# A change to a kernel

A Trainium2 kernel in Tile. Each change is traced through the code before it is run; then its result is given, and at the end why.

## The inputs

From the reference program:

~~~python
D_MODEL = 1024
BATCH = 1
SEQ = 256
DEPTH = 2
N_A = DEPTH // 2
N_B = DEPTH - N_A
CONV_WIDTH = 31
N_HEADS = 8
HEAD_DIM = 64
V_DIM = 2 * HEAD_DIM
QK_WIDTH = 2 * N_HEADS * HEAD_DIM
V_WIDTH = N_HEADS * V_DIM
N_BUCKETS = 32
MAX_DISTANCE = 128
Q_BLOCK = 128
N_EXPERTS = 16
N_GROUPS = 4
EXPERTS_PER_GROUP = N_EXPERTS // N_GROUPS
TOP_K = 2
D_EXPERT = 512
ALPHA = (2.0 * DEPTH) ** 0.25
BETA = (8.0 * DEPTH) ** -0.25
LN_EPS = 1e-5
DEPTH_2 = 1
N_META = 16
SSD_HEAD_DIM = 64
SSD_INNER = D_MODEL
SSD_HEADS = SSD_INNER // SSD_HEAD_DIM
SSD_GROUPS = 2
SSD_STATE = 128
SSD_CONV = 4
CHUNK = 128
SB_HEAD_DIM = 64
SB_WIDTH = D_MODEL
SB_HEADS = SB_WIDTH // SB_HEAD_DIM
MIX_WIDTH = SSD_INNER + SB_WIDTH
D_FF = 256 * ((8 * D_MODEL // 3 + 255) // 256)
FFN_CONV = 3
EPS = 1e-6
XBC_WIDTH = SSD_INNER + 2 * SSD_GROUPS * SSD_STATE
OFF_Z = 0
OFF_XBC = OFF_Z + SSD_INNER
OFF_DT = OFF_XBC + XBC_WIDTH
OFF_Q = OFF_DT + SSD_HEADS
OFF_K = OFF_Q + SB_WIDTH
OFF_V = OFF_K + SB_WIDTH
def setup_inputs(seed=0):
    out = dict(first_inputs(seed))
    for name, value in second_inputs(seed + 1).items():
        if name != "x":
            out[name + "_2"] = value
    return out
def setup_inputs(seed=0):
    import zlib
    import numpy as np
    out = dict(_drawn_inputs(seed))
    spreads = {}
    factors = {'b_subln_g': 2.852, 'ssd_conv_b_2': 6.832, 'ffn_conv_b_2': 8.0}
    for name, (base, spread) in spreads.items():
        noise = np.random.default_rng([zlib.crc32(name.encode()), seed]).standard_normal(out[name].shape)
        drawn = base * np.exp(spread * noise) if base else spread * noise
        out[name] = __import__('jax').numpy.asarray(drawn.astype(out[name].dtype))
    for name, factor in factors.items():
        out[name] = (out[name] * factor).astype(out[name].dtype)
    return out
~~~

## The kernel

This version passes the check below. Parts that the changes do not touch are left out, as marked.

~~~python
import math
from contextlib import ExitStack
import ml_dtypes
import numpy as np
import concourse.bass as bass
import concourse.tile as tile
from concourse import mybir
F32 = mybir.dt.float32
FR = mybir.dt.float32r
BF16 = mybir.dt.bfloat16
I32 = mybir.dt.int32
AF = mybir.ActivationFunctionType
ALU = mybir.AluOpType
AX = mybir.AxisListType
P = 128
D = 1024
KT = D // P
T = 256
TB = T // P
# ... lines 20 to 24 left out
NE = 16
NG = 4
EG = 4
DE = 512
# ... lines 29 to 47 left out
TAPS = 4
# ... lines 49 to 55 left out
NM = L - M0
COLS = {
    "a": [("b_pw1", 16), ("w_dw", KT * CW), ("b_dw", KT), ("a_g", KT), ("a_b", KT)],
    "m": [("subln_g", 1), ("mix_g0", KT), ("mix_b0", KT), ("ffn_g0", KT), ("ffn_b0", KT), ("mix_g1", KT), ("mix_b1", KT),
          ("router_w", KT * NE), ("groups", NE)],
# ... lines 61 to 63 left out
COL_AT = {}
# ... lines 65 to 69 left out
ROWS = [("b_pw2", D), ("mix_g0", D), ("mix_b0", D), ("ffn_g0", D), ("ffn_b0", D), ("mix_g1", D), ("mix_b1", D),
        ("ffn_post", D), ("router_b", NE), ("dt_bias", 16), ("a_log", 16), ("lam", 256)]
ROW_AT = {}
# ... lines 73 to 77 left out
def shape_constants():
# ... lines 79 to 82 left out
    return {
        "m": {"ident": np.eye(P), "iota": np.broadcast_to(1 + np.arange(CAP), (P, CAP)), "tie": np.broadcast_to(tie.reshape(1, 16), (P, 16))},
        "mb": {"before": i[:, None] < i[None, :], "ones_b": np.ones((P, P))},
        "e": {"tri": i[:, None] <= i[None, :], "mean": np.full((P, P), 1.0 / D), "ntri": -(i[:, None] >= i[None, :]).astype(np.float32),
# ... lines 87 to 105 left out
CST, CST_AT = {}, {}
# ... lines 107 to 115 left out
def pack(I):
# ... lines 117 to 120 left out
    a["xT"] = x.T.reshape(KT, P, T).transpose(1, 0, 2)
# ... lines 122 to 145 left out
    c["router_w"] = g["router_w"].reshape(KT, P, NE).transpose(1, 0, 2).reshape(P, -1)
    c["groups"] = (np.arange(P)[:, None] % 32 == np.arange(NE)[None, :]).astype(np.float32)
# ... lines 148 to 175 left out
    for l in range(DEPTH):
        us = []
        for p in range(NE // 2):
            for nm in ("moe_w_gate", "moe_w_up", "moe_w_down"):
                ua = [units_q(g[nm][l][2 * p + s]) for s in range(2)]
                for h in range(2):
                    for c in (slice(0, 1024), slice(1024, 2048)):
# ... lines 183 to 185 left out
    a["wk"] = units_p(g["w_kv"][:, :D], order)
    a["wq"] = units_p(g["b_w_q"][0], order)
    a["wv"] = np.concatenate([units_q(g["w_kv"][:, D + 512 * h:D + 512 * (h + 1)]) for h in range(2)])
# ... lines 189 to 195 left out
    a["wout"] = np.concatenate([units_p(wo2[D:], range(KT)), units_p(wo2[:D], range(KT))])
# ... lines 197 to 199 left out
class Net:
    LAG = LAGS[0]
    def __init__(self, tc, I, out, dbg=None):
        self.tc = tc
        self.nc = tc.nc
        self.I = I
# ... lines 206 to 209 left out
        self.live = []
# ... lines 211 to 215 left out
        self.held = {}
# ... lines 217 to 222 left out
        self.held[name] = pool.tile(list(src.shape), BF16 if name[-1] == "b" else F32, name=name)
        dma(self.held[name], src)
    def col(self, name, j=0, n=1):
        g, at = COL_AT[name]
        return self.held[f"cols_{g}"][:, at + j:at + j + n]
    def cst(self, name):
        g, at, n = CST_AT[name]
        return self.held[f"cst_{g}"][:, at:at + n]
    def row(self, name, pool, tag, late=False):
        at, n = ROW_AT[name]
        t = pool.tile([P, n], F32, tag=tag, name=f"row_{name}")
        src = self.I["rows"]
        (self.load if late else self.nc.scalar.dma_start)(t, bass.AP(tensor=src.tensor, offset=src.offset + at, ap=[[0, P], [1, n]]))
# ... lines 236 to 238 left out
    def bank(self, name):
        return self.ps.tile([P, 512], F32, tag="ps", name=name)
    def pool(self, ctx, name, bufs, side="right", **k):
        return ctx.enter_context(self.tc.tile_pool(name=name, bufs=bufs, side=side, reuse_waits="tile", **k))
    def order(self, phases):
        plan = []
        add = lambda nm, *ix: plan.extend((nm, i) for i in ix)
# ... lines 246 to 253 left out
        if "D" in phases:
# ... lines 255 to 295 left out
    def after(self, ins, prev):
        self.tc.add_manual_dep(ins.ins, prev.ins.name, mybir.DependencyInfo(mybir.DependencyClass.NoSync, mybir.DependencyReason.DATA), reason="order")
        return ins
    def expect(self, label, prev, engines=(mybir.EngineType.PE,)):
# ... lines 300 to 302 left out
        self.tc.add_manual_dep(hint, prev.ins.name, mybir.DependencyInfo(mybir.DependencyClass.NoSync, mybir.DependencyReason.DATA), reason="order")
# ... lines 304 to 307 left out
    def warm(self, n):
        pw = self.bank("warm")
        for _ in range(n):
            m = self.nc.tensor.matmul(pw, self.warm_b, self.warm_b[:, 0:1].to_broadcast([P, 512]), start=True, stop=True)
            self.tc.keep_in_program_order(m)
    def split_half(self, w, s, lo=None, pin=None):
        nc = self.nc
        w = w[s]
        h = self.wsp.tile([P, 1024], FR, tag="wh", name="wh")
        l = self.wsp.tile([P, 1024], FR, tag="wl", name="wl")
# ... lines 318 to 322 left out
        if lo == "both":
            for eng, c in ((nc.vector, slice(0, 512)), (nc.gpsimd, slice(512, 1024))):
                eng.tensor_tensor(l[:, c], w[:, c], h[:, c].bitcast(F32), ALU.subtract)
        else:
            eng.tensor_tensor(l, w, h.bitcast(F32), ALU.subtract)
# ... lines 328 to 368 left out
    def normalize(self, src, dst, name, table=None):
        nc = self.nc
        mv = self.tiny.tile([P, TB, 2], F32, tag="bnmv", name=f"mv_{name}")
        for tb in range(TB):
# ... lines 373 to 383 left out
        for tb in range(TB):
            c = slice(tb, tb + 1)
            nc.vector.tensor_scalar(dst[tb][:, :512], src[tb][0], mv[:, tb, 0:1], r[:, c], op0=ALU.subtract, op1=ALU.mult)
# ... lines 387 to 389 left out
    def to_fm(self, src, evac, name):
        nc = self.nc
        for i in range(KT // 2):
            bank = self.bank(f"fm_{name}{i}").rearrange("p (j t) -> p j t", j=2)
            for tb in range(TB):
                for j in range(2):
                    nc.tensor.transpose(bank[:, j, tb * P:(tb + 1) * P], src[tb][:, (2 * i + j) * P:(2 * i + j + 1) * P], self.ident)
# ... lines 397 to 401 left out
    def build(self, phases="ABCDE"):
        tc, nc = self.tc, self.nc
        self.order(phases)
        with ExitStack() as ctx:
# ... lines 406 to 416 left out
            self.yy = self.pool(cy, "yy", 1)
# ... lines 418 to 443 left out
            if "D" in phases:
# ... lines 445 to 459 left out
    def inject(self, name):
        xs = [self.act.tile([P, D], F32, tag=f"xacc{tb}", name=f"inj_{name}{tb}") for tb in range(TB)]
        for tb in range(TB):
# ... lines 463 to 467 left out
    def first_loads(self, between=lambda: None):
        nc = self.nc
        if self.plan and self.plan[0][0] == "pw1":
            for q in range(4):
                nc.sync.dma_start(self.xT[:, 2 * q:2 * q + 2], self.I["xT"][:, 2 * q:2 * q + 2])
# ... lines 473 to 477 left out
        self.ident = self.cst("ident")
        self.rbias = self.row("router_b", self.const, "router_b")
    def rel_bias(self, pool):
# ... lines 481 to 490 left out
        nc.scalar.dma_start(self.vecd, vec.unsqueeze(1).to_broadcast([NH, P, 384]))
    def open_a(self, late, early):
# ... lines 493 to 498 left out
        self.xT = self.pe1.tile([P, KT, T], F32, tag="big0", name="xT")
    def phase_a(self, late, early, c3):
        nc = self.nc
        a, a2, e1, e2, e4 = self.pl, self.pl2, self.pe1, self.pe2, self.pe4
        xT = self.xT
        PADW = CW - 1
        xh = a.tile([P, KT, T], FR, tag="ah", name="xh")
        xl = a.tile([P, KT, T], FR, tag="al", name="xl")
# ... lines 507 to 512 left out
        for q in range(4):
            s = slice(2 * q, 2 * q + 2)
            if q in XH_ACT:
                nc.scalar.activation(xh[:, s], xT[:, s], AF.Copy)
            else:
                nc.vector.tensor_copy(xh[:, s], xT[:, s])
            nc.vector.tensor_tensor(xl[:, s], xT[:, s], xh[:, s].bitcast(F32), ALU.subtract)
# ... lines 520 to 525 left out
        AT = [0] + [CONV_SHARED + i * CW for i in range(NPE - 1)]
        hph = e1.tile([P, NPE, PADW + T], FR, name="hph")
        hpl = e1.tile([P, NPE, PADW + T], FR, name="hpl")
        NW = AT[-1] + CW
        wch = e1.tile([P, NW], FR, name="wch")
        wcl = e1.tile([P, NW], F32, name="wcl")
        for at, j, n in ((0, CONV_PE[0], CONV_SHARED), (CONV_SHARED, CONV_PE[1], NW - CONV_SHARED)):
            taps = self.col("w_dw", j * CW, n)
            nc.gpsimd.tensor_copy(wch[:, at:at + n], taps)
            nc.gpsimd.tensor_tensor(wcl[:, at:at + n], taps, wch[:, at:at + n].bitcast(F32), ALU.subtract)
        def diags():
            n = 0
            for i in range(NPE):
                for k in range(0, taps_of(i), TAPS):
                    t = e4.tile([P, 2, TAPS, P], FR, tag="dg", name=f"dg{i}_{k}")
                    at, m = AT[i] + k, min(TAPS, taps_of(i) - k)
                    for s, w in enumerate((wch.bitcast(F32), wcl)):
                        if n < DIAGS or n % 2:
                            for q in range(m):
                                d = nc.scalar.activation(t[:, s, q], self.ident, AF.Copy, scale=w[:, at + q:at + q + 1])
                                if n == 0 and s == 0 and q == 0:
                                    self.tc.keep_in_program_order(d)
                        else:
                            nc.gpsimd.tensor_tensor(t[:, s, :m], self.ident.unsqueeze(1).to_broadcast([P, m, P]),
                                                    w[:, at:at + m].unsqueeze(2).to_broadcast([P, m, P]), ALU.mult)
                    n += 1
                    yield t
        def split_h(j):
            i = CONV_PE.index(j)
            nc.scalar.activation(hph[:, i], hp[:, j], AF.Copy)
            nc.gpsimd.tensor_tensor(hpl[:, i], hp[:, j], hph[:, i].bitcast(F32), ALU.subtract)
# ... lines 557 to 566 left out
        res = [self.act.tile([P, D], F32, tag=f"xacc{tb}", name=f"res{tb}") for tb in range(TB)]
        n = [self.act.tile([P, D], F32, tag=f"x{tb}", name=f"n{tb}") for tb in range(TB)]
        for j in range(KT):
# ... lines 570 to 581 left out
            sg = e2.tile([P, T], F32, tag="sg", name=f"sg{j}")
            nc.scalar.activation(sg, pb[:, 0], AF.Sigmoid, bias=self.col("b_pw1", KT + j))
            nc.vector.scalar_tensor_tensor(hp[:, j, PADW:], pb[:, 1], self.col("b_pw1", j), sg, op0=ALU.add, op1=ALU.mult)
# ... lines 585 to 587 left out
        bp2 = self.row("b_pw2", self.yy, "yl", late=True)
        for tb in range(TB):
            self.load(res[tb], self.I["x"][tb * P:(tb + 1) * P])
        for i, j in enumerate(CONV_PE):
            pc = self.bank(f"cv{j}")[:, :T]
            n_taps = taps_of(i)
            for c in range(0, n_taps, TAPS):
                t = dg.pop(0) if dg else next(dgs)
                for k in range(c, min(c + TAPS, n_taps)):
                    s = slice(k, k + T)
# ... lines 598 to 605 left out
        for tb in range(TB):
            halves.append([self.bank(f"ty{tb}{h}") for h in range(2)])
            for j in range(KT):
                nc.tensor.transpose(halves[tb][j // 4][:, j % 4 * P:(j % 4 + 1) * P], y[:, j, tb * P:(tb + 1) * P], self.ident)
        self.warm(W["a"])
        self.normalize(halves, n, "a", AF.Silu)
# ... lines 612 to 614 left out
        sh = a.tile([P, KT, T], FR, tag="ah", name="sh")
        sl = a.tile([P, KT, T], FR, tag="al", name="sl")
        def evac(j, pt):
            s = a2.tile([P, T], F32, tag="sil", name=f"sil{j}")
            nc.scalar.activation(s, pt, AF.Silu, bias=self.col("a_b", j), scale=self.col("a_g", j))
            nc.vector.tensor_copy(sh[:, j], s)
            nc.vector.tensor_tensor(sl[:, j], s, sh[:, j].bitcast(F32), ALU.subtract)
        self.to_fm(n, evac, "s")
        for tb in range(TB):
# ... lines 624 to 633 left out
    def proj_q(self, nm, units, ah, al, done, pp=None, lo=None):
        pp = pp or [[self.bank(f"{nm}_{tb}{nh}") for nh in range(2)] for tb in range(TB)]
        k0 = 0
        for u in units:
            w = self.unit(nm, u)
            hl = {}
            steps = [(kk, tb, nh) for kk in range(2) for tb in range(TB) for nh in range(2)]
            if u == KT // 2 - 1:
                steps.sort(key=lambda x: x[1:])
            for kk, tb, nh in steps:
# ... lines 644 to 648 left out
                s = slice(nh * 512, nh * 512 + 512)
                t = slice(tb * P, tb * P + P)
# ... lines 651 to 654 left out
    def mix_rows(self, l, late=True):
        return [self.row(f"mix_{c}{l}", self.yy, t, late) for c, t in (("g", "yh"), ("b", "yl"))]
    def moe(self, l, n, gname, bname, last_rings, rows):
        nc = self.nc
        with ExitStack() as ctx:
            b1 = self.pool(ctx, f"mb1_{l}", 1)
            b2 = self.pool(ctx, f"mb2_{l}", 2)
            self.LAG = LAGS[1]
            self.retire = {r: f"moe{l}" for r in last_rings}
            xacc = n
            xnh, xnl = [], []
            for tb in range(TB):
                xnh.append(self.act.tile([P, D], FR, tag=f"x{tb}", name=f"nh_{l}{tb}"))
                xnl.append(b1.tile([P, D], FR, tag=f"nl{tb}", name=f"nl_{l}{tb}"))
                nc.scalar.activation(xnh[tb], n[tb], AF.Copy)
            g_row, b_row = rows
            x1T = b1.tile([P, KT, T], F32, tag="xe", name=f"x1T{l}")
            def evac(j, pt):
                d = x1T[:, j]
                if j // 2 % 2 == 0:
                    nc.vector.tensor_scalar(d, pt, self.col(gname, j), self.col(bname, j), op0=ALU.mult, op1=ALU.add)
                else:
                    nc.scalar.activation(d, pt, AF.Identity, bias=self.col(bname, j), scale=self.col(gname, j))
            self.to_fm(n, evac, f"x1T{l}")
            lg = self.bank(f"lg{l}")
            for k in range(KT):
                r = slice(32 * (k % 4), 32 * (k % 4) + 32)
                nc.tensor.matmul(lg[r, :T], self.col("router_w", NE * k, 32), x1T[:, k], start=k < 4, stop=k >= 4)
            lgs = b1.tile([P, T], F32, tag="h", name=f"lgs{l}")
            nc.scalar.activation(lgs, lg[:, :T], AF.Copy)
            pa = self.bank(f"aff{l}")
            for tb in range(TB):
                nc.tensor.matmul(pa[:, tb * NE:(tb + 1) * NE], lgs[:, tb * P:(tb + 1) * P], self.col("groups", 0, NE), start=True, stop=True)
            aff = b1.tile([P, TB, NE], F32, name=f"affs{l}")
            nc.scalar.activation(aff, pa[:, :TB * NE].rearrange("p (t e) -> p t e", t=TB), AF.Sigmoid)
# ... lines 690 to 696 stand in the diff
                for tb in range(TB):
# ... lines 698 to 706 stand in the diff
                        c = slice(j * P, (j + 1) * P)
                        for tb in range(TB):
                            sel = st[:, tb].rearrange("p e s -> p (e s)")
                            i0 = nc.tensor.matmul(px[:, k], xnh[tb][:, c], sel, start=tb == 0, stop=False)
                            if g:
                                self.after(i0, self.upped)
                            nc.tensor.matmul(px[:, k], xnl[tb][:, c], sel, start=False, stop=tb == TB - 1)
                        if k:
                            nc.scalar.activation(xe[:, j], px[:, k], AF.Identity, bias=self.col(bname, j), scale=self.col(gname, j))
                        else:
# ... lines 717 to 733 stand in the diff
                self.upped = nc.tensor.matmul(ps[64:128], b, rb, start=first, stop=last)
            def both(i, k):
                return [w.rearrange("p (k n) -> p k n", k=k) for w in self.unit(f"moe{l}", i)]
            def up(p, q, xe, name):
                ps = self.bank(f"{name}{l}{p}")
                for h in range(2):
                    for s in range(2):
                        wa, wb = both(12 * p + 4 * q + 2 * h + s, 2)
                        for kk in range(2):
                            k = 4 * h + 2 * s + kk
                            o = P * (p % 2)
                            col2(ps, xe[:, k, o:o + 64], xe[:, k, o + 64:o + 128], wa[:, kk], wb[:, kk], k == 0, k == KT - 1)
                return ps
            def combine(yh, yl, sT, p, last=None, tbs=range(TB)):
                pin = (lambda ins: self.after(ins, self.upped)) if last and p < 7 or tbs == [0] else lambda ins: None
                for tb in tbs:
                    for nh in range(2):
                        pc = last[tb][nh] if last else self.bank(f"pc{l}{p}{tb}{nh}")
                        s = slice(nh * 512, nh * 512 + 512)
                        pin(nc.tensor.matmul(pc, sT[:, tb], yh[:, s], start=not last, stop=False))
                        pin(nc.tensor.matmul(pc, sT[:, tb], yl[:, s], start=False, stop=not last or p == 7))
# ... lines 755 to 762 stand in the diff
                self.after(nc.vector.scalar_tensor_tensor(xacc[tb], n[tb], ALPHA, g_row, op0=ALU.mult, op1=ALU.mult), self.taken)
                nc.vector.scalar_tensor_tensor(xacc[tb], b_row, ALPHA, xacc[tb], op0=ALU.mult, op1=ALU.add)
            prev = sums = None
            def split(tb, high, low, eng):
                xh, xl = [self.act.tile([P, D], FR, tag=t, name=f"x{c}_{l}{tb}") for c, t in (("h", high), ("l", low))]
                nc.scalar.activation(xh, xacc[tb], AF.Copy)
                eng.tensor_tensor(xl, xacc[tb], xh.bitcast(F32), ALU.subtract)
                return xh, xl
            def residual(tb, xh, xl):
                for nh in range(2):
                    s = slice(nh * 512, (nh + 1) * 512)
                    nc.tensor.matmul(sums[tb][nh], identr, xh[:, s], start=True, stop=False)
                    nc.tensor.matmul(sums[tb][nh], identr, xl[:, s], start=False, stop=False)
            for p in range(8):
                if p == 7:
                    parts = split(0, "x0", "x1", nc.gpsimd)
                pg = up(p, 0, xe, "pg")
                if p == 7:
# ... lines 781 to 806 stand in the diff
                for k in range(4):
                    nc.tensor.transpose(pt[:, k], h[:, k * P:(k + 1) * P], self.ident)
# ... lines 809 to 816 stand in the diff
                    for kk in range(2):
                        wa, wb = both(12 * p + 8 + 2 * hh + kk, 1)
                        k = 2 * hh + kk
                        for nh in range(2):
                            s = slice(nh * 512, nh * 512 + 512)
                            col2(py[nh], hT[:, k, 0:64], hT[:, k, 64:128], wa[:, 0, s], wb[:, 0, s], k == 0, k == 3)
                yh = self.yy.tile([P, D], FR, tag="yh", name=f"yh{l}{p}")
                yl = self.yy.tile([P, D], FR, tag="yl", name=f"yl{l}{p}")
                for nh in range(2):
                    s = slice(nh * 512, nh * 512 + 512)
                    nc.scalar.activation(yh[:, s], py[nh], AF.Copy, scale=gc)
                    nc.vector.scalar_tensor_tensor(yl[:, s], py[nh], gc, yh[:, s].bitcast(F32), op0=ALU.mult, op1=ALU.subtract)
                prev = (yh, yl, sT, p)
            combine(*prev, sums)
            if f"y{2 * l + 1}0" in self.dbg:
                for tb in range(TB):
                    t = self.act.tile([P, D], F32, tag=f"xacc{tb}", name=f"d_{l}{tb}")
                    for nh in range(2):
                        nc.vector.tensor_copy(t[:, nh * 512:(nh + 1) * 512], sums[tb][nh])
                    self.dump(f"y{2 * l + 1}{tb}", t)
        self.LAG = LAGS[0]
        return [self.act.tile([P, D], F32, tag=f"xacc{tb}", name=f"y_{l}{tb}") for tb in range(TB)], sums
    def rank(self, pool, v, n, name):
        nc = self.nc
        g = v.shape[1]
        vi = v.unsqueeze(2).to_broadcast([P, g, n, n])
        vj = v.unsqueeze(3).to_broadcast([P, g, n, n])
        tie = self.cst("tie").rearrange("p (j i) -> p j i", j=4)[:, :n, :n].unsqueeze(1).to_broadcast([P, g, n, n])
        d = pool.tile([P, g, n, n], F32, tag="h", name=f"rkd_{name}")
        nc.vector.tensor_tensor(d, vi, vj, ALU.subtract)
        nc.vector.tensor_tensor(d, d, tie, ALU.is_ge)
        rk = pool.tile([P, g, n], F32, tag=f"rk{g}", name=f"rk_{name}")
        nc.vector.tensor_reduce(rk, d, AX.X, ALU.add)
        return rk
    def route(self, l, b1, aff):
        nc = self.nc
        t1 = lambda name, shape, dt=F32, tag=None: b1.tile(shape, dt, tag=tag or name, name=f"{name}{l}")
        sel = t1("sel", [P, TB * NG, EG])
        nc.vector.tensor_tensor(sel.rearrange("p (t g) e -> p t (g e)", t=TB), aff, self.rbias.unsqueeze(1).to_broadcast([P, TB, NE]), ALU.add)
        rk = self.rank(b1, sel, EG, f"e{l}")
        top = t1("top", [P, TB * NG, EG])
        nc.vector.scalar_tensor_tensor(sel, rk, 1.5, sel, op0=ALU.is_lt, op1=ALU.mult)
        gs = t1("gs", [P, TB, NG])
        nc.vector.tensor_reduce(gs.rearrange("p t g -> p (t g)"), sel, AX.X, ALU.add)
        nc.vector.tensor_scalar(top, rk, 1.5, None, op0=ALU.is_lt)
        rg = self.rank(b1, gs, NG, f"g{l}")
        mask = t1("mask", [P, TB, NE], tag="sel")
        maskb = t1("maskb", [P, TB, NE], BF16)
        for m in (maskb, mask):
            nc.vector.scalar_tensor_tensor(m.rearrange("p t (g e) -> p (t g) e", g=NG), rg.rearrange("p t g -> p (t g)").unsqueeze(2).to_broadcast([P, TB * NG, EG]),
                                           0.5, top, op0=ALU.is_lt, op1=ALU.mult)
        pp = self.bank(f"pos{l}")
        nc.tensor.matmul(pp[:, 0:16], self.cst("before"), maskb[:, 0], start=True, stop=True)
        nc.tensor.matmul(pp[:, 16:32], self.cst("ones_b"), maskb[:, 0], start=True, stop=False)
        nc.tensor.matmul(pp[:, 16:32], self.cst("before"), maskb[:, 1], start=False, stop=True)
        nc.tensor.matmul(pp[:, 32:48], self.cst("ones_b"), maskb[:, 0], start=True, stop=False)
        nc.tensor.matmul(pp[:, 32:48], self.cst("ones_b"), maskb[:, 1], start=False, stop=True)
        nmf = t1("nmf", [P, 1])
        nc.vector.tensor_reduce(nmf, pp[:, 32:48], AX.X, ALU.max)
        nmax = t1("nmax", [P, 1], I32)
        nc.vector.tensor_copy(nmax, nmf)
        posm = t1("posm", [P, TB, NE])
        nc.vector.scalar_tensor_tensor(posm, pp[:, 0:32].rearrange("p (t e) -> p t e", t=TB), 1.0, mask, op0=ALU.add, op1=ALU.mult)
        self.warm(W["pos"][l])
        gates = t1("gates", [P, TB, NE])
        nc.vector.tensor_tensor(gates, aff, mask, ALU.mult)
        gsum = t1("gsum", [P, TB])
        nc.vector.tensor_reduce(gsum, gates, AX.X, ALU.add)
        nc.vector.reciprocal(gsum, gsum)
        nc.vector.tensor_tensor(gates, gates, gsum.unsqueeze(2).to_broadcast([P, TB, NE]), ALU.mult)
        return posm, nmax, gates
    def overflow(self, l, b1, xnh, xnl, identr, gname, bname, posm, gates, nmax, xacc):
        nc, tc = self.nc, self.tc
        units = self.I[f"moe{l}"]
        def chunk(p, i, kk):
            i, kk = i - i % 2 + kk // 2, i % 2 * 2 + kk % 2
            w = self.yy.tile([P, D], F32, tag="yl", name="ovw")[:, :512]
            nc.sync.dma_start(w, units[bass.ds(p * 12 + i, 1), :, kk * 512:(kk + 1) * 512].rearrange("o p n -> p (o n)"))
            return w
        count = nc.values_load(nmax[0:1, 0:1], min_val=0, max_val=T)
        with tc.If(count > CAP, label=f"over{l}"):
# ... lines 898 to 904 stand in the diff
                        j = 4 * h + k
                        c = slice(j * P, (j + 1) * P)
                        nc.tensor.matmul(pt[:, k], xnh[tb][:, c], identr, start=True, stop=False)
                        nc.tensor.matmul(pt[:, k], xnl[tb][:, c], identr, start=False, stop=True)
                        nc.vector.tensor_scalar(xT[:, j], pt[:, k], self.col(gname, j), self.col(bname, j), op0=ALU.mult, op1=ALU.add)
                with tc.For_i(0, NE // 2) as p:
                    for s in range(2):
                        pq = []
                        for q in range(2):
                            ps = self.bank(f"ov{q}")
                            for k in range(KT):
                                nc.tensor.matmul(ps, xT[:, k], chunk(p, 4 * q + 2 * (k // 4) + s, k % 4), start=k == 0, stop=k == KT - 1)
                            pq.append(ps)
                        hh = self.yy.tile([P, 2, DE], F32, tag="yh", name="ovh")
                        h, hT = hh[:, 0], hh[:, 1].rearrange("p (k s) -> p k s", k=4)
                        nc.scalar.activation(h, pq[0], AF.Silu)
                        nc.vector.tensor_tensor(h, h, pq[1], ALU.mult)
                        pt = self.bank("ovt").rearrange("p (k s) -> p k s", k=4)
                        for k in range(4):
                            nc.tensor.transpose(pt[:, k], h[:, k * P:(k + 1) * P], self.ident)
                        nc.vector.tensor_copy(hT, pt)
                        for nh in range(2):
                            ps = self.bank("ovy")
                            for k in range(4):
                                nc.tensor.matmul(ps, hT[:, k], chunk(p, 8 + 2 * (k // 2) + s, 2 * (k % 2) + nh), start=k == 0, stop=k == 3)
                            x = xacc[tb][:, nh * 512:(nh + 1) * 512]
                            nc.vector.scalar_tensor_tensor(x, ps, gov[:, tb, s:s + 1], x, op0=ALU.mult, op1=ALU.add)
                    sh = b1.tile([P, NE - 2], F32, tag="sel", name="ovsh")
                    nc.vector.tensor_copy(sh, gov[:, tb, 2:])
                    nc.vector.tensor_copy(gov[:, tb, :NE - 2], sh)
    def attention(self, n, c3):
# ... lines 936 to 940 left out
        if self.vecd is None:
# ... lines 942 to 944 left out
        g_row = self.row("ffn_g0", self.yy, "yh")
        b_row = self.row("ffn_b0", self.yy, "yl")
        top = ExitStack()
        ex = self.pool(top, "pcx", 1)
        xh = ex.tile([P, KT, T], FR, name="cxh")
        xl = ex.tile([P, KT, T], FR, name="cxl")
        def evac(j, pt):
            t = e4.tile([P, 384], F32, tag="e", name=f"xt{j}")[:, :T]
            self.moved = nc.scalar.activation(t, pt, AF.Identity, bias=self.col("ffn_b0", j), scale=self.col("ffn_g0", j))
            nc.vector.tensor_copy(xh[:, j], t)
            (nc.gpsimd if j in (1, 3, 5) else nc.vector).tensor_tensor(xl[:, j], t, xh[:, j].bitcast(F32), ALU.subtract)
# ... lines 956 to 964 left out
        xacc = n
        def dense(nm, u, done):
# ... lines 967 to 977 left out
            if nm == "wk":
                done(slice(0, 2), pb)
        V = [e1.tile([P, D], F32, name=f"V{tb}") for tb in range(TB)]
        def values(nh):
            pp = [self.bank(f"wv{nh}{tb}") for tb in range(TB)]
            for u in range(2):
                w = self.unit("wv", 2 * nh + u)
                for s in range(2):
                    wh, wl = [t.rearrange("p (k m) -> p k m", k=2) for t in self.split_half(w, s)]
                    for kk in range(2):
                        k = 4 * u + 2 * s + kk
                        for tb in range(TB):
                            t = slice(tb * P, tb * P + P)
# ... lines 991 to 1004 left out
        def scores(u, kt, qt):
            bt = bias(u)
            pbs = {}
            for b in range(2):
                for hh in range(2):
                    pbs[hh, b] = self.bank(f"sc{u}{hh}{b}")
                for q in range(2):
                    for hh in range(2):
                        r = slice(64 * hh, 64 * hh + 64)
# ... lines 1014 to 1021 left out
            for b in range(2):
                for hh in range(2):
# ... lines 1024 to 1028 left out
                    nc.vector.tensor_reduce(m[:, 0:1], e[:, :256], AX.X, ALU.max, negate=True)
                    nc.vector.tensor_reduce(m[:, 1:2], e[:, 256:], AX.X, ALU.max, negate=True)
# ... lines 1031 to 1033 left out
            for hh in range(2):
# ... lines 1035 to 1037 left out
                for i, s in enumerate((slice(0, 256), slice(256, 384))):
# ... lines 1039 to 1043 left out
        def flipped(u, ps):
            pTs = []
            for hh in range(2):
                pt = self.bank(f"pT{u}{hh}")
                for i in range(3):
                    nc.tensor.transpose(pt[:, i * P:(i + 1) * P], ps[hh][:, i * P:(i + 1) * P], self.ident)
                pT = e2.tile([P, 384], F32, tag="pT", name=f"pTs{u}{hh}")
                nc.scalar.activation(pT, pt[:, :384], AF.Copy)
                pTs.append(pT)
            return pTs
        def attend(u, pTs):
            po = self.bank(f"av{u}").rearrange("p (q h d) -> p q h d", q=2, h=2)
            for hh in range(2):
                pT = pTs[hh]
                vs = slice((2 * u + hh) * P, (2 * u + hh + 1) * P)
# ... lines 1059 to 1068 left out
            nc.vector.tensor_tensor(o.rearrange("p q h d -> p (q h) d"), po.rearrange("p q h d -> p (q h) d"),
                                    r.unsqueeze(2).to_broadcast([P, 4, P]), ALU.mult)
            return o
        def finish(u, o):
            pt = self.bank(f"oT{u}").rearrange("p (h t) -> p h t", h=2)
            for hh in range(2):
                for q in range(2):
                    nc.tensor.transpose(pt[:, hh, q * P:(q + 1) * P], o[:, q, hh], self.ident)
            s = slice(2 * u, 2 * u + 2)
            nc.scalar.activation(oh[:, s], pt, AF.Copy, scale=gl)
            nc.vector.scalar_tensor_tensor(ol[:, s], pt, gl, oh[:, s].bitcast(F32), op0=ALU.mult, op1=ALU.subtract)
        kq = project(0)
        self.tc.keep_in_program_order(nc.vector.tensor_tensor(lpp, lp[:, :, 0], lp[:, :, 1], ALU.mult))
        nc.vector.tensor_reduce(le, lpp, AX.X, ALU.add)
        nc.scalar.activation(le, le, AF.Exp)
        nc.vector.tensor_tensor(nlam, le[:, 1:2], le[:, 0:1], ALU.subtract)
# ... lines 1085 to 1088 left out
        for tb in range(TB):
            self.tc.keep_in_program_order(nc.vector.scalar_tensor_tensor(xacc[tb], n[tb], ALPHA, g_row, op0=ALU.mult, op1=ALU.mult))
            nc.vector.scalar_tensor_tensor(xacc[tb], b_row, ALPHA, xacc[tb], op0=ALU.mult, op1=ALU.add)
        oh = a.tile([P, NH, T], FR, tag="coh", name="coh")
        ol = a.tile([P, NH, T], FR, tag="col", name="col")
# ... lines 1094 to 1110 left out
        add = lambda tb, nh, pp: nc.vector.tensor_tensor(
            xacc[tb][:, nh * 512:(nh + 1) * 512], pp, xacc[tb][:, nh * 512:(nh + 1) * 512], ALU.add)
# ... lines 1113 to 1124 left out
        self.norm_rows(xacc, "l1", AF.Sigmoid)
        late.close()
        self.open_ring(c3, "ring4", RING4)
        return xacc
    def second(self, n):
        tc, nc = self.tc, self.nc
        self.flush()
        with ExitStack() as ctx:
# ... lines 1133 to 1141 left out
            xih = e1.tile([P, KT, L], FR, tag="xih", name="xih")
            xil = e1.tile([P, KT, L], FR, tag="xil", name="xil")
# ... lines 1144 to 1147 left out
    def tile_p(self, wh, wl, pb, rh, rl, at, n):
        wh, wl = [t.rearrange("p (k m) -> p k m", k=KT) for t in (wh, wl)]
        for k in range(KT):
            self.mm3(pb, wh[:, k], wl[:, k], rh[:, k, at:at + n], rl[:, k, at:at + n], k == 0, k == KT - 1)
    def mixer(self, ctx, n, hT, xih, xil, e1):
# ... lines 1153 to 1172 left out
        def evac(j, pt):
            self.moved = nc.scalar.activation(hT[:, j, NMETA:], pt, AF.Identity, bias=self.col("fin_b", j), scale=self.col("fin_g", j))
            nc.vector.tensor_scalar(xih[:, j], hT[:, j], self.col("mix_pre", j), None, op0=ALU.mult)
            nc.vector.scalar_tensor_tensor(xil[:, j], hT[:, j], self.col("mix_pre", j), xih[:, j].bitcast(F32), op0=ALU.mult, op1=ALU.subtract)
# ... lines 1177 to 1194 left out
        wdh = s1.tile([P, KT, 16], FR, name="wdh")
        wdl = s1.tile([P, KT, 16], FR, name="wdl")
        wd = self.col("w_dt", 0, KT * 16).rearrange("p (k n) -> p k n", k=KT)
        nc.vector.tensor_copy(wdh, wd)
        nc.vector.tensor_tensor(wdl, wd, wdh.bitcast(F32), ALU.subtract)
        def dense(done, at=0, n=L, nm="win", rhs=None):
# ... lines 1201 to 1210 left out
            self.tile_p(wh, wl, pb, rh, rl, at, n)
# ... lines 1212 to 1214 left out
        VT = s1.tile([P, 3, D], F32, name="VT")
        def conv(t, dst):
            def done(pb):
# ... lines 1218 to 1224 left out
                st["silu"] = nc.scalar.activation(dst, pb, AF.Silu)
# ... lines 1226 to 1233 left out
        def vtrans(j):
            pv = self.bank(f"vt{j}")
            for b, at in enumerate(ROWS_AT):
                nc.tensor.transpose(pv[:, b * P:(b + 1) * P], vfs[j][:, at:at + P], self.ident)
            nc.scalar.activation(VT[:, :, j * P:(j + 1) * P], pv[:, :3 * P].rearrange("p (b d) -> p b d", b=3), AF.Copy)
        st = {}
# ... lines 1240 to 1243 left out
        def rms_h():
# ... lines 1245 to 1250 left out
            for c, at in enumerate(ROWS_AT):
                mm(pm[:, L + c:L + c + 1], sqa[:, at:at + P], self.cst("mean")[:, 0:1], start=True, stop=True)
# ... lines 1253 to 1257 left out
        def ssd_dt():
# ... lines 1259 to 1266 left out
            for c, at in enumerate(ROWS_AT):
                nc.tensor.transpose(pd[:, c * SH:(c + 1) * SH], df[:, at:at + P], self.ident[:SH, :SH])
            x, u, s, q = f3("dtx"), f3("dtu"), f3("dts"), f3("dtq")
            v = nc.vector
            v.tensor_tensor(x, pd[:, :3 * SH].rearrange("p (c h) -> p c h", c=3), st["rt"].unsqueeze(2).to_broadcast([P, 3, SH]), ALU.mult)
            v.tensor_tensor(x, x, db.unsqueeze(1).to_broadcast([P, 3, SH]), ALU.add)
# ... lines 1273 to 1276 left out
        def ssd_dt2():
# ... lines 1278 to 1289 left out
            v.tensor_tensor(dt, dt, self.cst("last").unsqueeze(2).to_broadcast([P, 3, SH]), ALU.mult)
            v.scalar_tensor_tensor(Adt, dt, -1.0, al.unsqueeze(1).to_broadcast([P, 3, SH]), op0=ALU.mult, op1=ALU.mult)
# ... lines 1292 to 1315 left out
        def btrans():
            pb = self.bank("pBT").rearrange("p (c g n) -> p c g n", c=2, g=2)
            for c in range(2):
                for g in range(2):
                    nc.tensor.transpose(pb[:, c, g], BC[:, g, c * P:(c + 1) * P], self.ident)
            nc.scalar.activation(BT, pb, AF.Copy)
        def cbmat():
            for g in range(2):
                pc = self.bank(f"pcb{g}")[:, :NM]
                for at, (q, w) in zip(ROWS_AT, QC):
                    mm(pc[:, q:q + w], BC[:, g, at:at + P], BC[:, 2 + g, q + M0:q + M0 + w], start=True, stop=True)
                for c, (q, w) in enumerate(QC):
                    nc.vector.tensor_tensor(CB[:, g, q:q + w], pc[:, q:q + w], tri[:, TRI_AT[c]:TRI_AT[c] + w], ALU.mult)
        Xdt = s1.tile([P, 3, D], F32, name="Xdt")
        Xdd = [self.act.tile([P, D], F32, tag=f"x{c}", name=f"Xdd{c}") for c in range(2)]
        def xtrans(j):
            px = self.bank(f"pxs{j}")
            for c, at in enumerate(ROWS_AT):
                nc.tensor.transpose(px[:, c * P:(c + 1) * P], xs[:, j, at:at + P], self.ident)
            s = slice(j * P, (j + 1) * P)
            hs = slice(2 * j, 2 * j + 2)
            nc.vector.tensor_tensor(Xdt[:, :, s].rearrange("p c (h d) -> p c h d", h=2), px[:, :3 * P].rearrange("p (c h d) -> p c h d", c=3, h=2),
                                    dt[:, :, hs].unsqueeze(3).to_broadcast([P, 3, 2, 64]), ALU.mult)
        def xdecay(j):
            s = slice(j * P, (j + 1) * P)
            hs = slice(2 * j, 2 * j + 2)
            for c in range(2):
                nc.gpsimd.tensor_tensor(Xdd[c][:, s].rearrange("p (h d) -> p h d", h=2), Xdt[:, c, s].rearrange("p (h d) -> p h d", h=2),
                                        dec[:, c, hs].unsqueeze(2).to_broadcast([P, 2, 64]), ALU.mult)
        prev = [self.act.tile([P, D], F32, tag=f"xacc{c}", name=f"prev{c}") for c in range(2)]
        def states(g):
            s = slice(512 * g, 512 * g + 512)
# ... lines 1348 to 1350 left out
            nc.scalar.activation(prev[0][:, s], ps[0], AF.Copy)
            v3 = lambda t: t.rearrange("p (h d) -> p h d", h=8)
            nc.vector.tensor_tensor(v3(prev[1][:, s]), v3(ps[0]), cdec[:, 8 * g:8 * g + 8].unsqueeze(2).to_broadcast([P, 8, 64]), ALU.mult)
            nc.vector.tensor_tensor(prev[1][:, s], ps[1], prev[1][:, s], ALU.add)
        tiles = [(8, BC[:, 0]), (9, BC[:, 1]), (10, BC[:, 2]), (11, BC[:, 3])] + [(t, xs[:, t]) for t in range(KT)]
# ... lines 1356 to 1372 left out
        for t in range(21):
            if t == 20:
                dense(qkdone(0, 0), at=M0, n=NM)
            elif t < 3:
# ... lines 1377 to 1379 left out
                elif t == 2:
# ... lines 1381 to 1391 left out
        oh = s1.tile([P, KT, NM], FR, name="soh")
        ol = s1.tile([P, KT, NM], FR, name="sol")
# ... lines 1394 to 1400 left out
        def ssd_head(h):
# ... lines 1402 to 1407 left out
            if i == 0:
                yd[j] = self.bank(f"yd{j}")
                for c, (q, w) in enumerate(QC[1:]):
                    mm(yd[j][:, q + YO:q + YO + w], prev[c][:, j * P:(j + 1) * P], BC[:, 2 + g, q + M0:q + M0 + w], start=True, stop=True)
                eA = s2.tile([P, W2], F32, tag="eA", name=f"eA{j}")
                for e in range(2):
                    r = slice(64 * e, 64 * e + 64)
# ... lines 1415 to 1428 left out
        nones = s1.tile([P, P], FR, name="nones_r")
        nc.vector.tensor_copy(nones, self.cst("nones"))
        ntri = s1.tile([P, P], FR, name="ntri_r")
        nc.vector.tensor_copy(ntri, self.cst("ntri"))
        zs, ws = {}, {}
        parts = e1.tile([P, KT, NM], FR, tag="mixT", name="zparts").rearrange("p k n -> p (k n)")[:, :4 * NZ].rearrange("p (h s n) -> p h s n", h=2, s=2)
        def sb_scores(j):
            qT, kT = qk[j, 0], qk[j, 1]
            add = dict(start=False, stop=True, skip_group_check=True)
            rows = [slice(64 * i, 64 * i + 64) for i in range(2)]
            z2 = [self.bank(f"z{2 * j + i}") for i in range(2)]
            for at, (q, w), n in zip(ROWS_AT, ((0, N1), (N1, N2), (N1 + N2, N3)), (0, P - M0, 2 * P - M0)):
                for z, r in zip(z2, rows):
                    mm(z[:, q:q + w], kT[r, at:at + P], qT[r, n:NM], **(add if q else dict(start=True, stop=True)))
            out = []
            for i, z in enumerate(z2):
# ... lines 1445 to 1456 left out
                nc.vector.tensor_tensor(el, e, eh.bitcast(F32), ALU.subtract)
                out.append((eh, el))
            return out
        def sb_sum(h, e):
# ... lines 1461 to 1466 left out
            for x in e:
                mm(z[:, N1 - N2:N1 + N2].rearrange("p (r n) -> p r n", r=2)[:, :, N2 - N3:], nones, x[:, N1 + N2:].unsqueeze(1).to_broadcast([P, 2, N3]), **add)
            w = ws[h] = s2.tile([P, NZ], F32, tag="zw", name=f"zw{h}")
            nc.scalar.activation(w, z[:, :NZ], AF.Exp)
        def sb_out(j):
            po = self.bank(f"sbo{j}")[:, :NM]
            for c, (q, at, n) in enumerate(((0, 0, N1), (P - M0, N1, N2), (2 * P - M0, N1 + N2, N3))):
                for i in range(2):
                    h = 2 * j + i
                    mm(po[64 * i:64 * i + 64, q:NM], VT[:, c, h * 64:h * 64 + 64], ws[h][:, at:at + n], start=c == 0, stop=c == 2)
            nc.scalar.activation(oh[:, j], po, AF.Copy, scale=self.col("sb_g", j))
            nc.vector.scalar_tensor_tensor(ol[:, j], po, self.col("sb_g", j), oh[:, j].bitcast(F32), op0=ALU.mult, op1=ALU.subtract)
# ... lines 1479 to 1484 left out
        def zdone(j):
            def done(pb):
                if pb is not None:
                    zraw(j)(pb)
                zf = st["z", j]
                st["silu"] = nc.scalar.activation(zf, zf, AF.Silu)
# ... lines 1491 to 1495 left out
        for j in range(KT):
# ... lines 1497 to 1500 left out
            for i in range(2):
                if j < KT - 1:
                    dense(qkdone(j + 1, i), **({} if i else dict(at=M0, n=NM)))
                else:
                    dense(zraw(i), at=M0, n=NM)
                if i:
                    ssd_out(j, Ms)
                elif j:
# ... lines 1509 to 1516 left out
        dense(late.append, at=M0, n=NM)
        sb_out(KT - 1)
        self.dump("ysb", oh.bitcast(F32))
        self.preload(AF.Silu)
        for j in range(KT):
            if j < 3:
                zdone(j)(late[0] if j == 2 else None)
            else:
                dense(zdone(j), at=M0, n=NM)
# ... lines 1526 to 1529 left out
        yh, yl = xih[:, :, :NM], xil[:, :, :NM]
        for j in range(KT):
# ... lines 1532 to 1534 left out
            self.tc.keep_in_program_order(nc.scalar.activation(yh[:, j], y[:, j], AF.Copy, scale=self.col("ssd_g", j)))
            nc.vector.scalar_tensor_tensor(yl[:, j], y[:, j], self.col("ssd_g", j), yh[:, j].bitcast(F32), op0=ALU.mult, op1=ALU.subtract)
# ... lines 1537 to 1540 left out
        for j in range(KT):
# ... lines 1542 to 1551 left out
            dense(mdone, n=NM, rhs=(yh, yl), nm="wout")
# ... lines 1553 to 1558 left out
    def ffn(self, hT, mixT, e1):
        nc = self.nc
        with ExitStack() as ctx:
# ... lines 1562 to 1564 left out
            xh = e1.tile([P, KT, L], FR, tag="xih", name="fxh")[:, :, :NM]
# ... lines 1566 to 1587 left out
            def back(tb, h):
                pt = self.bank(f"hm{tb}{h}")
# ... lines 1590 to 1679 left out
    I = {}
    for name, v in arrays.items():
        I[name] = nc.dram_tensor(f"in_{name}", v.shape, mybir.dt.from_np(v.dtype), kind="ExternalInput").ap()
# ... lines 1683 to 1687 left out
~~~

## The check

Each version is built for the chip and then run in the instruction-level simulator with its race detector on. The run must end, and the outputs must be finite and agree with the reference within bounds. A version can fail by a data race, a semaphore race, a deadlock, NaN or inf, wrong values, a read of memory that it has not written, or a refusal by the build. The simulator fills memory that was never written with NaN and refuses most reads of bytes that still belong to an earlier tile. Tile gives a tile its slot at its first write; tiles of one tag take their slots in the order in which the code first writes them, while other ready work may be reordered; a deadlock over slots is found when the kernel is built.

## Change 1, to the kernel above

~~~diff
--- before.py
+++ after.py
@@ -690,7 +690,13 @@
             self.warm(W["lg"])
             for tb in range(TB):
                 self.tc.keep_in_program_order(nc.vector.tensor_tensor(xnl[tb], n[tb], xnh[tb].bitcast(F32), ALU.subtract))
+            idg = b1.tile([P, TB, P + 2 * NE], FR, name=f"idg{l}")
+            identr = idg[:, 0, :P]
+            nc.gpsimd.tensor_copy(idg[:, :, :P], self.ident.unsqueeze(1).to_broadcast([P, TB, P]))
             posm, nmax, gates = self.route(l, b1, aff)
+            gate_hl = idg[:, :, P:].rearrange("p t (e s) -> p t e s", s=2)
+            nc.vector.tensor_copy(gate_hl[:, :, :, 0], gates)
+            nc.vector.tensor_tensor(gate_hl[:, :, :, 1], gates, gate_hl[:, :, :, 0].bitcast(F32), ALU.subtract)
             sTs = b1.tile([P, 2, TB, P], FR, tag="sT", name=f"sT{l}")
             def select(g):
                 st = b1.tile([P, TB, 4, CAP], FR, tag="S", name=f"S{l}{g}")
@@ -698,9 +704,10 @@
                     nc.vector.tensor_tensor(st[:, tb], self.cst("iota").unsqueeze(1).to_broadcast([P, 4, CAP]),
                                             posm[:, tb, 4 * g:4 * g + 4].unsqueeze(2).to_broadcast([P, 4, CAP]), ALU.is_equal)
                 return st
-            def gather(g, st):
-                xe = b1.tile([P, KT, 2 * P], F32, tag="xe", name=f"xe{l}{g}")
-                for i in range(KT // 2):
+            def gather(g, st, steps=range(KT // 2), xe=None):
+                if xe is None:
+                    xe = b1.tile([P, KT, 2 * P], F32, tag="xe", name=f"xe{l}{g}")
+                for i in steps:
                     px = self.bank(f"px{l}{g}{i}").rearrange("p (k s) -> p k s", k=2)
                     for k in range(2):
                         j = 2 * i + k
@@ -717,17 +724,17 @@
                             self.taken = nc.vector.tensor_scalar(xe[:, j], px[:, k], self.col(gname, j), self.col(bname, j), op0=ALU.mult, op1=ALU.add)
                 return xe
             def slots(p, st):
-                pt = self.bank(f"pst{l}{p}")
+                pt = self.bank(f"pst{l}{p}")[:, :TB * (P + 2 * NE)].rearrange("p (t s) -> p t s", t=TB)
                 sT = sTs[:, p % 2]
                 q = 2 * (p % 2)
                 gc = b2.tile([P, 1], F32, tag="gc", name=f"gc{l}{p}")
                 for tb in range(TB):
-                    nc.tensor.transpose(pt[:, tb * P:(tb + 1) * P], st[:, tb, q:q + 2].rearrange("p e s -> p (e s)").bitcast(F32), self.ident)
+                    nc.tensor.matmul(pt[:, tb], st[:, tb, q:q + 2].rearrange("p e s -> p (e s)"), idg[:, tb], start=True, stop=True)
+                nc.vector.tensor_copy(sT, pt[:, :, :P])
                 for e in range(2):
-                    for tb in range(TB):
-                        nc.tensor.matmul(pt[64 * e:64 * e + 64, TB * P:TB * P + 1], st[:, tb, q + e].bitcast(F32), gates[:, tb, 2 * p + e:2 * p + e + 1], start=tb == 0, stop=tb == TB - 1)
-                nc.vector.tensor_copy(sT, pt[:, :TB * P].rearrange("p (t s) -> p t s", t=TB))
-                nc.vector.tensor_copy(gc, pt[:, TB * P:TB * P + 1])
+                    r = slice(64 * e, 64 * e + 64)
+                    at = P + 4 * p + 2 * e
+                    nc.vector.tensor_reduce(gc[r], pt[r, :, at:at + 2], AX.XY, ALU.add)
                 return sT, gc
             def col2(ps, a, b, ra, rb, first, last):
                 nc.tensor.matmul(ps[0:64], a, ra, start=first, stop=last)
@@ -755,8 +762,6 @@
                         if not last:
                             nc.vector.tensor_tensor(xacc[tb][:, s], pc, xacc[tb][:, s], ALU.add)
             st = select(0)
-            identr = b1.tile([P, P], FR, name=f"identr{l}")
-            nc.vector.tensor_copy(identr, self.ident)
             self.preload(AF.Silu)
             xe = gather(0, st)
             for tb in range(TB):
@@ -781,26 +786,24 @@
                     sums = [[self.bank(f"sum{l}{tb}{nh}") for nh in range(2)] for tb in range(TB)]
                     residual(0, *parts)
                     parts = split(1, "xacc0", "x0", nc.vector)
+                h = b1.tile([P, DE], F32, tag="h", name=f"h{l}{p}")
+                nc.scalar.activation(h, pg, AF.Silu)
                 if p == 1:
                     self.expect(f"over{l}", self.upped)
-                if p > 1:
-                    sg[p] = slots(p, st)
+                    combine(*prev)
+                    self.overflow(l, b1, xnh, xnl, identr, gname, bname, posm, gates, nmax, xacc)
                 pu = up(p, 1, xe, "pu")
                 if p == 7:
                     residual(1, *parts)
-                h = b1.tile([P, DE], F32, tag="h", name=f"h{l}{p}")
-                nc.scalar.activation(h, pg, AF.Silu)
+                if p % 2 and p < 7:
+                    st = select(p // 2 + 1)
                 if p == 7:
                     self.preload("natural_log_exp_and_others")
                 nc.vector.tensor_tensor(h, h, pu, ALU.mult)
                 if p == 0:
-                    sg = {q: slots(q, st) for q in range(2)}
+                    sg = {0: slots(0, st)}
                 elif p % 2 and p < 7:
-                    st = select(p // 2 + 1)
-                    if p == 1:
-                        combine(*prev)
-                        self.overflow(l, b1, xnh, xnl, identr, gname, bname, posm, gates, nmax, xacc)
-                    xe = gather(p // 2 + 1, st)
+                    xe = gather(p // 2 + 1, st, range(3 if p == 1 else 4))
                 else:
                     combine(*prev, sums, [0])
                 pt = self.bank(f"pht{l}{p}").rearrange("p (k s) -> p k s", k=4)
@@ -809,8 +812,14 @@
                 hT = b1.tile([P, 4, P], F32, tag="h", name=f"hT{l}{p}")
                 nc.scalar.activation(hT[:, 0:2], pt[:, 0:2], AF.Copy)
                 nc.vector.tensor_copy(hT[:, 2:4], pt[:, 2:4])
+                if p == 0:
+                    sg[1] = slots(1, st)
+                elif p == 1:
+                    gather(1, st, range(3, 4), xe)
                 if p > 1:
                     combine(*prev, sums, range(TB) if p % 2 and p < 7 else [1])
+                if 0 < p < 7:
+                    sg[p + 1] = slots(p + 1, st)
                 sT, gc = sg.pop(p)
                 py = [self.bank(f"py{l}{p}{nh}") for nh in range(2)]
                 for hh in range(2):
@@ -898,7 +907,7 @@
             gov = b1.tile([P, TB, NE], F32, tag="top", name=f"gov{l}")
             nc.vector.scalar_tensor_tensor(gov, posm, CAP + 0.5, gates, op0=ALU.is_gt, op1=ALU.mult)
             for tb in range(TB):
-                xT = b1.tile([P, KT, P], F32, tag="xe", name="ovx")
+                xT = self.yy.tile([P, D], F32, tag="yh", name="ovx").rearrange("p (k n) -> p k n", k=KT)
                 for h in range(2):
                     pt = self.bank("ovt").rearrange("p (k s) -> p k s", k=4)
                     for k in range(4):
~~~

### Trace

1. Hunks in order.
- H1: new `idg` [P, 2, 160] FR in `b1`; `identr` becomes `idg[:, 0, :P]`; gate high and low parts fill columns 128..159.
- H2: `gather` takes `steps` and `xe`.
- H3: `slots` uses one FR matmul per `tb` into a 320-column view of bank `pst`; `gc` comes from `tensor_reduce`.
- H4: old `identr` tile removed.
- H5: `h` and its Silu move ahead of `pu`; `combine` and `overflow` at p=1 move ahead of `up(1, 1, xe)`; `select` moves earlier; the p=1 gather covers steps 0..2.
- H6: `slots(1)`, gather step 3 and `slots(p + 1)` move after `hT`.
- H7: in `overflow`, `xT` moves from `b1` tag "xe" to `yy` tag "yh".

2. H1, writers. GpSimd writes `idg[:, :, :128]` from `self.ident`, SBUF to SBUF, legal for that engine. VectorE writes `gate_hl[..., 0]` and `[..., 1]` at step 2, columns 128+2e and 129+2e for e=0..15. All 160 columns of both `tb` are written before `slots(0)`. `identr` is first read in `overflow` or `residual`, after the GpSimd copy. Growth: 1280 B added, 512 B removed per partition.

3. H3, shapes. The stationary operand is two experts by `CAP` slots. The rows `64 * e` in the old code fix `CAP` = 64, so M=128. The moving operand `idg[:, tb]` has N=160, both operands FR. Outputs: tb=0 columns 0..159, tb=1 columns 160..319, within 512. Does the second `start=True` spoil the first result? The Trainium skill, "PSUM — Partial Sum Buffer", states that a first matmul clears written-bits and leaves data. Nothing accumulates afterwards, so both results stay readable.

4. H3, values. Row m of `pt[:, tb, :128]` is the transposed selection, as before. Column 128+2E+s holds the gate part s of expert E for the token in slot m. `at = P + 4 * p + 2 * e` is 128+2(2p+e): p=0,e=0 gives 128..129; p=3,e=1 gives 142..143; p=7,e=1 gives 158..159, the last columns. `AX.XY` sums two `tb` and two parts. A slot is filled from at most one `tb`, so the sum is high plus low, the gate. Input and output both start at partition 0 or 64. Both readers of the bank are VectorE.

5. H5/H6, which `st` reaches `slots`. p=0: `slots(0)`, `slots(1)` with select(0). p=1: `st = select(1)`, then `slots(2, st)` with q=0, experts 4,5. p=2: `slots(3)`, q=2, experts 6,7. p=3: select(2), `slots(4)`. p=6: `slots(7)` with select(3). `sg.pop(p)` finds its entry at every p. Tag "S": each reader of select(g) is traced before select(g+1), so one slot suffices.

6. `sTs` halves. `slots(p + 1)` overwrites half (p+1)%2, which held sT of p-1. Does `combine` still need it? At p=1 `combine(*prev)` is traced at the top of the trip. At p=2 `[0]` runs in the `else`, `[1]` just above `slots(3)`. At p=3 `range(TB)` sits just above `slots(4)`. Every read precedes the overwrite in trace order. `gc` has two slots: gc(p+1) replaces gc(p-1), whose readers ended in trip p-1.

7. Split gather. At p=1 steps 0..2 write `xe[:, 0:6]` of a new tile, step 3 writes `xe[:, 6:8]` after `hT`. The first reader is `up(2, 0, xe)`, later. The old `xe` is last read by `up(1, 1, xe)`, traced before the new tile's first write. Complete and ordered.

8. Why H7 exists. `overflow` now runs while `xe` of group 0 still awaits `up(1, 1, xe)`, so tag "xe" in `b1` (bufs 1) is taken. `h` of p=1 is also live across the block; the printed lines of `overflow` use "top", "sel", "yl" and "yh", not "h".

9. H7, slot count. `self.yy = self.pool(cy, "yy", 1)`: one slot per tag. Users of tag "yh" around the block at p=1:
- `yh` of p=0: last read by `combine(*prev)`, traced before `overflow`; free in time.
- `ovx`: `xT = self.yy.tile([P, D], F32, tag="yh", name="ovx")`, first written by `tensor_scalar(xT[:, j], pt[:, k], ...)` before the loop. It takes the slot.
- `ovh`: `hh = self.yy.tile([P, 2, DE], F32, tag="yh", name="ovh")`, traced inside `with tc.For_i(0, NE // 2) as p`, once per `s`.

10. Does `ovx` release the slot before `ovh` needs it? Run tb=0, first trip.
- s=0: 16 matmuls `matmul(ps, xT[:, k], chunk(...))` read `ovx`. Then `activation(h, pq[0], AF.Silu)` is the first write of `ovh`(s=0) and needs the only "yh" slot.
- s=1: 16 more matmuls read `xT[:, k]`, so `ovx` cannot be released before these finish.
- Could s=1's matmuls go first? Their weights come from `chunk`, tag "yl" in the same pool, one slot, first written in code order: chunks 1..16 for s=0 gate and up, 17..24 for s=0 `ovy`, 25..40 for s=1.
- Chunk 25 needs chunks 17..24 released. Chunk 17's reader is `matmul(ps, hT[:, k], chunk(...))`, and `hT` is `hh[:, 1]`, part of `ovh`(s=0).
- The cycle: `ovh`(s=0) needs the release of `ovx`; that needs the s=1 matmuls; those need chunk 25; that needs the `ovy` matmuls of s=0; those need `ovh`(s=0).
- Independently, `ovx` is written outside the loop and read on all 8 trips, so it must hold its slot for the whole loop.

11. Does the branch being skipped save it? `tc.If(count > CAP)` decides at run time, yet slots are given when the block is scheduled at build. The cycle of step 10 lies in traced code and arises for l=0 whatever `count` is. Before the change `ovx` had tag "xe" and `ovh` had "yh" to itself.

12. PSUM pressure. Around the block `pg` is consumed by the moved Silu, and `pu` is not yet opened, so fewer banks are live than before. In later trips four `sums` banks stay live; each `slots` bank is drained by VectorE without needing another bank. The line creating `sums` has its condition and the pool size in lines left out.

13. Removed block H4 carried only the VectorE copy into `identr`; its readers now depend on the GpSimd write of step 2. The FR matmul with N=160 and the strided FR writes break no operand rule found in steps 2 to 4; builder checks on them cannot be settled from the printed lines.

14. Weighing. Steps 2 to 8 close. Step 10 gives a slot cycle on tag "yh" with one slot, certain on every schedule and found when the kernel is built. A builder refusal of the new FR operands would come earlier in tracing but is only possible. The forecast is a deadlock reported at build, in `overflow` of layer 0, at the first write of `ovh`.

Verdict before the run: it deadlocks (chance of passing: 6 in 100).

### Result

The version deadlocked.

~~~text
DeadlockException: Deadlock detected!
Tile ovh_2118 (needed by I-2119, InstActivation from kernel.py::929) is waiting for a slot of tag 'yh' of pool 'yy' (bufs=1); all of that tag's slots are held by ovx_2029.
Tile ovw_2131 (needed by I-2132, InstDMACopy from kernel.py::903) is waiting for a slot of tag 'yl' of pool 'yy' (bufs=1); all of that tag's slots are held by ovw_2128.
If the tiles on a line above must be live at the same time, raise bufs= for their tag or give some of them another tag.
  line 1693, in kernel: with tile.TileContext(nc) as tc:
~~~

## Trying a fix

Step 10 found this fault. Line one is its tag "yh" half: ovh_2118 waits for the one slot that ovx_2029 holds. Line two is its tag "yl" half: ovw_2131 waits behind ovw_2128, a chunk whose matmul needs `hT` inside `ovh`. `ovx` and `ovh` need separate slots.

~~~diff
--- before.py
+++ after.py
@@ -900,5 +900,5 @@
         def chunk(p, i, kk):
             i, kk = i - i % 2 + kk // 2, i % 2 * 2 + kk % 2
-            w = self.yy.tile([P, D], F32, tag="yl", name="ovw")[:, :512]
+            w = b1.tile([P, 512], F32, tag="S", name="ovw")
             nc.sync.dma_start(w, units[bass.ds(p * 12 + i, 1), :, kk * 512:(kk + 1) * 512].rearrange("o p n -> p (o n)"))
             return w
@@ -925,5 +925,5 @@
                                 nc.tensor.matmul(ps, xT[:, k], chunk(p, 4 * q + 2 * (k // 4) + s, k % 4), start=k == 0, stop=k == KT - 1)
                             pq.append(ps)
-                        hh = self.yy.tile([P, 2, DE], F32, tag="yh", name="ovh")
+                        hh = self.yy.tile([P, 2, DE], F32, tag="yl", name="ovh")
                         h, hT = hh[:, 0], hh[:, 1].rearrange("p (k s) -> p k s", k=4)
                         nc.scalar.activation(h, pq[0], AF.Silu)
~~~

`ovx` keeps "yh" through the loop, `ovh` takes "yl", and the chunks take "S". `select(0)` has its last readers in trip 0 and `select(1)` comes after `overflow`, so "S" is free. A chunk of 512 floats fills exactly the 2048 B of `TB * 4 * CAP`, so nothing grows. The remaining risks are the 768 B that `idg` adds net, and a fault behind the deadlock in values, races or banks. These look smaller than the cure. Chance of passing: 82 in 100.

The patched version passed the check.

The run confirms that distinct tags for `ovx`, `ovh` and `ovw` break the cycle and that no second fault shows; the patched version was not run on a chip. The printed text does not show whether the inputs of the check make `count` exceed `CAP`, so the pass settles the build of the block but does not by itself show that its body was executed. The patch cures the fault and keeps the whole change. It gives up only freedom on "S": the chunks wait for `slots(1, st)`, and `select(1)` for the chunks. A larger `bufs` for `yy` would be another place only with space freed elsewhere (not run).

## Why change 1 failed

The rule comes from the message: tiles of one tag that must be live together need more slots or different tags. `yy` is created with one slot per tag, and the moved `xT` is read across the whole loop in which `hh` is first written. Before the change `ovx` had tag "xe" in `b1`, so `ovh` had "yh" to itself inside the block, and the chunks on "yl" could drain through it.

On a chip. The build stops while the instructions are being ordered, so no program exists and nothing reaches a chip.

The trace in hindsight. Step 10 decided it, and its chunk count holds: 16, 8, then 16. Step 11 is confirmed: the build stopped although the block is conditional. Step 12 errs in two points, and neither touches the cause. It says that the condition on `sums` is left out, but `if p == 7:` stands directly above the line that creates `sums`, so the four banks are live only from the last trip on. It also says that fewer banks are live around the block than before, but the old code had read both `pg` and `pu` before `overflow`, so neither was held across the block in either version. Only the PSUM pool size is left out. The patched version keeps the `idg` matmul, the strided FR writes and the new bank order, so the doubts of steps 12 and 13 are settled for the build and the simulator.

To carry over. When a tile is moved to another tag, look up that pool's `bufs` and list every tile of the tag first written between the moved tile's first write and last read, including code under `tc.If` and `tc.For_i`; with one slot, such a tile deadlocks the build if the last read depends on it, directly or through the slots of other tags. Check the reverse as well: whether the moved tile is first written while a tile already on that tag still has reads to come that depend on the moved one.
